# Moving the memory normalisation and the cross-attention K/V projections from the first mixer to the output projection and cross-attention stages

A Trainium2 kernel in Tile, reviewed for correctness before it was run.

## The reference

~~~python
import numpy as np
import jax, jax.numpy as jnp
from jax import lax
D_MODEL = 2048
BATCH = 1
SEQ = 256
DEPTH = 2
HEAD_DIM = 128
ROPE_THETA = 10000.0
NORM_EPS = 1e-6
NEG_INF = -1e30
BIG = 1e9
Q_BLOCK = 128
NSA_HEADS = 4
MLA_HEADS = 6
DIL_HEADS = 6
MIX_WIDTH = (NSA_HEADS + MLA_HEADS + DIL_HEADS) * HEAD_DIM
CMP_LEN = 32
CMP_STRIDE = 16
CMP_HIDDEN = 128
SLC_BLOCK = 64
SLC_TOPK = 16
NSA_WINDOW = 512
Q_LORA = 512
KV_LORA = 512
QK_NOPE = 128
QK_ROPE = 64
V_HEAD = 128
DIL_PATTERNS = ((128, 1), (512, 4), (2048, 16))
MEM_LEN = 256
XATTN_HEADS = 4
XATTN_DIM = XATTN_HEADS * HEAD_DIM
D_FF = 4 * D_MODEL
NSA_Q_W = NSA_HEADS * HEAD_DIM
NSA_KV_W = 6 * HEAD_DIM
NSA_GATE_W = 3 * NSA_HEADS
DIL_W = 3 * DIL_HEADS * HEAD_DIM
IN_SPLITS = (NSA_Q_W, NSA_KV_W, NSA_GATE_W, Q_LORA, KV_LORA, QK_ROPE, DIL_W)
D_IN = NSA_Q_W + NSA_KV_W + NSA_GATE_W + Q_LORA + KV_LORA + QK_ROPE + DIL_W
kernel_name = 'hybrid_nsa_mla_dilated_trunk'
def rms_norm(x, g):
    xf = x.astype(jnp.float32)
    y = xf * lax.rsqrt(jnp.mean(xf * xf, axis=-1, keepdims=True) + NORM_EPS)
    return (y * g.astype(jnp.float32)).astype(x.dtype)
def rope_tables(pos, dim):
    inv = ROPE_THETA ** (-jnp.arange(0, dim, 2, dtype=jnp.float32) / dim)
    ang = pos.astype(jnp.float32)[..., None] * inv
    return jnp.cos(ang), jnp.sin(ang)
def apply_rope(x, cos, sin):
    xf = x.astype(jnp.float32)
    x1, x2 = jnp.split(xf, 2, axis=-1)
    c, s = cos[:, None], sin[:, None]
    return jnp.concatenate([x1 * c - x2 * s, x2 * c + x1 * s], axis=-1).astype(x.dtype)
def heads(t, n):
    B, S, _ = t.shape
    return t.reshape(B, S, n, -1).transpose(0, 2, 1, 3)
def merge_heads(t):
    B, H, S, d = t.shape
    return t.transpose(0, 2, 1, 3).reshape(B, S, H * d)
def banded_attention(q, k, v, window, block=Q_BLOCK):
    L, dh = q.shape[-2], q.shape[-1]
    nb = -(-L // block)
    Lp = nb * block
    n_prev = -(-window // block)
    def to_blocks(t):
        t = jnp.pad(t, [(0, 0)] * (t.ndim - 2) + [(0, Lp - L), (0, 0)])
        return t.reshape(t.shape[:-2] + (nb, block, dh))
    def band(t):
        tp = jnp.pad(t, [(0, 0)] * (t.ndim - 3) + [(n_prev, 0), (0, 0), (0, 0)])
        return jnp.concatenate([tp[..., j:j + nb, :, :] for j in range(n_prev + 1)], axis=-2)
    qb = to_blocks(q)
    kband = band(to_blocks(k))
    vband = band(to_blocks(v))
    qpos = jnp.arange(Lp).reshape(nb, block)[:, :, None]
    kpos = (jnp.arange(nb)[:, None] - n_prev) * block + jnp.arange((n_prev + 1) * block)[None, :]
    dist = qpos - kpos[:, None, :]
    mask = (dist >= 0) & (dist <= window) & (kpos[:, None, :] >= 0)
    s = jnp.einsum('...nqd,...nkd->...nqk', qb, kband, preferred_element_type=jnp.float32) * dh ** -0.5
    s = jnp.where(mask, s, NEG_INF)
    lse = jax.nn.logsumexp(s, axis=-1)
    p = jnp.exp(s - lse[..., None])
    o = jnp.einsum('...nqk,...nkd->...nqd', p.astype(v.dtype), vband)
    o = o.reshape(o.shape[:-3] + (Lp, dh))[..., :L, :]
    lse = lse.reshape(lse.shape[:-2] + (Lp,))[..., :L]
    return o, lse
def causal_attention_blocked(q, k, v):
    B, H, S, dq = q.shape
    nb = S // Q_BLOCK
    qb = q.reshape(B, H, nb, Q_BLOCK, dq).transpose(2, 0, 1, 3, 4)
    kpos = jnp.arange(S)
    def one(args):
        qi, b = args
        s = jnp.einsum('bhqd,bhkd->bhqk', qi, k, preferred_element_type=jnp.float32) * dq ** -0.5
        tq = b * Q_BLOCK + jnp.arange(Q_BLOCK)
        s = jnp.where(kpos[None, :] <= tq[:, None], s, NEG_INF)
        p = jax.nn.softmax(s, axis=-1)
        return jnp.einsum('bhqk,bhkd->bhqd', p.astype(v.dtype), v)
    o = lax.map(one, (qb, jnp.arange(nb)))
    return o.transpose(1, 2, 0, 3, 4).reshape(B, H, S, v.shape[-1])
def nsa_attention(q, kv, gate_logits, positions, cos, sin, cmp_pos_emb, w_ck1, w_ck2, w_cv1, w_cv2):
    B, H, S, dh = q.shape
    k_cr, v_cr, k_sr, v_sr, k_wr, v_wr = jnp.split(kv, 6, axis=-1)
    n_cmp = (S - CMP_LEN) // CMP_STRIDE + 1
    cmp_idx = np.arange(n_cmp)[:, None] * CMP_STRIDE + np.arange(CMP_LEN)[None, :]
    cmp_end = cmp_idx[:, -1]
    def compress(t, w1, w2):
        blk = t[:, cmp_idx] + cmp_pos_emb
        return jax.nn.gelu(blk.reshape(B, n_cmp, CMP_LEN * dh) @ w1) @ w2
    cos_c, sin_c = rope_tables(positions[:, cmp_end], dh)
    k_c = apply_rope(compress(k_cr, w_ck1, w_ck2)[:, None], cos_c, sin_c)[:, 0]
    v_c = compress(v_cr, w_cv1, w_cv2)
    n_slc = S // SLC_BLOCK
    n_sel = min(SLC_TOPK, n_slc)
    k_s = apply_rope(k_sr[:, None], cos, sin)[:, 0].reshape(B, n_slc, SLC_BLOCK, dh)
    v_s = v_sr.reshape(B, n_slc, SLC_BLOCK, dh)
    slc_start = np.arange(n_slc) * SLC_BLOCK
    overlap = ((cmp_idx[:, 0, None] < slc_start[None, :] + SLC_BLOCK) &
               (cmp_end[:, None] >= slc_start[None, :])).astype(np.float32)
    cmp_end_j = jnp.asarray(cmp_end)
    blk_ids = jnp.arange(n_slc)
    bidx = jnp.arange(B)[:, None, None]
    scale = dh ** -0.5
    nqb = S // Q_BLOCK
    qb = q.reshape(B, H, nqb, Q_BLOCK, dh).transpose(2, 0, 1, 3, 4)
    def one(args):
        qi, b = args
        tq = b * Q_BLOCK + jnp.arange(Q_BLOCK)
        s = jnp.einsum('bhqd,bcd->bhqc', qi, k_c, preferred_element_type=jnp.float32) * scale
        cmask = cmp_end_j[None, :] <= tq[:, None]
        p = jnp.where(cmask, jax.nn.softmax(jnp.where(cmask, s, NEG_INF), axis=-1), 0.0)
        o_c = jnp.einsum('bhqc,bcd->bhqd', p.astype(v_c.dtype), v_c)
        imp = jnp.einsum('bhqc,cj->bqj', p, overlap)
        cur = tq // SLC_BLOCK
        forced = (blk_ids[None, :] == 0) | (blk_ids[None, :] == cur[:, None]) | (blk_ids[None, :] == cur[:, None] - 1)
        valid = blk_ids[None, :] <= cur[:, None]
        imp = jnp.where(forced, BIG, jnp.where(valid, imp, -BIG))
        _, sel = lax.top_k(imp, n_sel)
        ks = k_s[bidx, sel]
        vs = v_s[bidx, sel]
        tok = sel[..., None] * SLC_BLOCK + jnp.arange(SLC_BLOCK)
        smask = (tok <= tq[None, :, None, None]).reshape(B, 1, Q_BLOCK, n_sel * SLC_BLOCK)
        s2 = jnp.einsum('bhqd,bqnkd->bhqnk', qi, ks, preferred_element_type=jnp.float32)
        s2 = jnp.where(smask, s2.reshape(B, H, Q_BLOCK, n_sel * SLC_BLOCK) * scale, NEG_INF)
        p2 = jax.nn.softmax(s2, axis=-1).reshape(B, H, Q_BLOCK, n_sel, SLC_BLOCK)
        o_s = jnp.einsum('bhqnk,bqnkd->bhqd', p2.astype(vs.dtype), vs)
        return o_c, o_s
    o_c, o_s = lax.map(one, (qb, jnp.arange(nqb)))
    o_c = o_c.transpose(1, 2, 0, 3, 4).reshape(B, H, S, dh)
    o_s = o_s.transpose(1, 2, 0, 3, 4).reshape(B, H, S, dh)
    k_w = jnp.broadcast_to(apply_rope(k_wr[:, None], cos, sin), (B, H, S, dh))
    v_w = jnp.broadcast_to(v_wr[:, None], (B, H, S, dh))
    o_w, _ = banded_attention(q, k_w, v_w, NSA_WINDOW)
    g = jax.nn.sigmoid(gate_logits).reshape(B, S, H, 3).transpose(0, 2, 1, 3)
    return g[..., 0:1] * o_c + g[..., 1:2] * o_s + g[..., 2:3] * o_w
def dilated_attention(q, k, v):
    B, H, S, dh = q.shape
    outs, lses = [], []
    for window, dil in DIL_PATTERNS:
        L = S // dil
        def sub(t):
            return t.reshape(B, H, L, dil, dh).transpose(0, 1, 3, 2, 4)
        o, lse = banded_attention(sub(q), sub(k), sub(v), window // dil)
        outs.append(o.transpose(0, 1, 3, 2, 4).reshape(B, H, S, dh))
        lses.append(lse.transpose(0, 1, 3, 2).reshape(B, H, S))
    w = jax.nn.softmax(jnp.stack(lses, axis=0), axis=0)
    o = w[0][..., None] * outs[0].astype(jnp.float32) + w[1][..., None] * outs[1].astype(jnp.float32) \
        + w[2][..., None] * outs[2].astype(jnp.float32)
    return o.astype(q.dtype)
def hybrid_mixer(h, positions, cos, sin, cos_r, sin_r, w_in, cmp_pos_emb, w_cmp_k1, w_cmp_k2, w_cmp_v1,
                 w_cmp_v2, g_q_lora, g_kv_lora, w_uq, w_ukv, w_out):
    proj = h @ w_in
    cuts = [int(c) for c in np.cumsum(IN_SPLITS)[:-1]]
    nsa_q, nsa_kv, nsa_g, cq, ckv, kr, dil_qkv = jnp.split(proj, cuts, axis=-1)
    q_a = apply_rope(heads(nsa_q, NSA_HEADS), cos, sin)
    o_a = nsa_attention(q_a, nsa_kv, nsa_g, positions, cos, sin, cmp_pos_emb, w_cmp_k1, w_cmp_k2, w_cmp_v1, w_cmp_v2)
    qm = heads(rms_norm(cq, g_q_lora) @ w_uq, MLA_HEADS)
    q_pe = apply_rope(qm[..., QK_NOPE:], cos_r, sin_r)
    kvm = heads(rms_norm(ckv, g_kv_lora) @ w_ukv, MLA_HEADS)
    k_nope, v_m = kvm[..., :QK_NOPE], kvm[..., QK_NOPE:]
    k_pe = apply_rope(kr[:, None], cos_r, sin_r)
    q_m = jnp.concatenate([qm[..., :QK_NOPE], q_pe], axis=-1)
    k_m = jnp.concatenate([k_nope, jnp.broadcast_to(k_pe, k_nope.shape[:-1] + (QK_ROPE,))], axis=-1)
    o_b = causal_attention_blocked(q_m, k_m, v_m)
    dq, dk, dv = jnp.split(dil_qkv, 3, axis=-1)
    o_c = dilated_attention(apply_rope(heads(dq, DIL_HEADS), cos, sin),
                            apply_rope(heads(dk, DIL_HEADS), cos, sin),
                            heads(dv, DIL_HEADS))
    o = jnp.concatenate([o_a, o_b, o_c], axis=1)
    return merge_heads(o) @ w_out
def memory_cross_attention(h, mem_n, w_xq, w_xkv, w_xo):
    q = heads(h @ w_xq, XATTN_HEADS)
    k, v = jnp.split(mem_n @ w_xkv, 2, axis=-1)
    k, v = heads(k, XATTN_HEADS), heads(v, XATTN_HEADS)
    s = jnp.einsum('bhqd,bhkd->bhqk', q, k, preferred_element_type=jnp.float32) * HEAD_DIM ** -0.5
    p = jax.nn.softmax(s, axis=-1)
    o = jnp.einsum('bhqk,bhkd->bhqd', p.astype(v.dtype), v)
    return merge_heads(o) @ w_xo
def squared_relu_mlp(h, w_up, w_down):
    return jnp.square(jax.nn.relu(h @ w_up)) @ w_down
def setup_inputs(seed: int = 0) -> dict:
    key = jax.random.key(seed)
    keys = list(jax.random.split(key, 32))
    it = iter(keys)
    def w(shape, fan_in):
        return jax.random.normal(next(it), shape, jnp.float32) * fan_in ** -0.5
    def gain(n):
        return 1.0 + 0.05 * jax.random.normal(next(it), (DEPTH, n), jnp.float32)
    x = jax.random.normal(next(it), (BATCH, SEQ, D_MODEL), jnp.float32)
    mem = jax.random.normal(next(it), (BATCH, MEM_LEN, D_MODEL), jnp.float32)
    offset = jax.random.randint(next(it), (BATCH, 1), 0, 4096, dtype=jnp.int32)
    positions = offset + jnp.arange(SEQ, dtype=jnp.int32)[None, :]
    return {
        'x': x,
        'mem': mem,
        'positions': positions,
        'g_mix_pre': gain(D_MODEL),
        'w_in': w((DEPTH, D_MODEL, D_IN), D_MODEL),
        'cmp_pos_emb': w((DEPTH, CMP_LEN, HEAD_DIM), 4),
        'w_cmp_k1': w((DEPTH, CMP_LEN * HEAD_DIM, CMP_HIDDEN), CMP_LEN * HEAD_DIM),
        'w_cmp_k2': w((DEPTH, CMP_HIDDEN, HEAD_DIM), CMP_HIDDEN),
        'w_cmp_v1': w((DEPTH, CMP_LEN * HEAD_DIM, CMP_HIDDEN), CMP_LEN * HEAD_DIM),
        'w_cmp_v2': w((DEPTH, CMP_HIDDEN, HEAD_DIM), CMP_HIDDEN),
        'g_q_lora': gain(Q_LORA),
        'g_kv_lora': gain(KV_LORA),
        'w_uq': w((DEPTH, Q_LORA, MLA_HEADS * (QK_NOPE + QK_ROPE)), Q_LORA),
        'w_ukv': w((DEPTH, KV_LORA, MLA_HEADS * (QK_NOPE + V_HEAD)), KV_LORA),
        'w_out': w((DEPTH, MIX_WIDTH, D_MODEL), MIX_WIDTH),
        'g_mix_post': gain(D_MODEL),
        'g_mem_pre': gain(D_MODEL),
        'g_mem_kv': gain(D_MODEL),
        'w_xq': w((DEPTH, D_MODEL, XATTN_DIM), D_MODEL),
        'w_xkv': w((DEPTH, D_MODEL, 2 * XATTN_DIM), D_MODEL),
        'w_xo': w((DEPTH, XATTN_DIM, D_MODEL), XATTN_DIM),
        'g_mem_post': gain(D_MODEL),
        'g_mlp_pre': gain(D_MODEL),
        'w_up': w((DEPTH, D_MODEL, D_FF), D_MODEL),
        'w_down': w((DEPTH, D_FF, D_MODEL), D_FF),
        'g_mlp_post': gain(D_MODEL),
    }
def reference(x, mem, positions, g_mix_pre, w_in, cmp_pos_emb, w_cmp_k1, w_cmp_k2, w_cmp_v1, w_cmp_v2,
              g_q_lora, g_kv_lora, w_uq, w_ukv, w_out, g_mix_post, g_mem_pre, g_mem_kv, w_xq, w_xkv, w_xo,
              g_mem_post, g_mlp_pre, w_up, w_down, g_mlp_post):
    cos, sin = rope_tables(positions, HEAD_DIM)
    cos_r, sin_r = rope_tables(positions, QK_ROPE)
    h = x
    for l in range(DEPTH):
        y = hybrid_mixer(rms_norm(h, g_mix_pre[l]), positions, cos, sin, cos_r, sin_r, w_in[l], cmp_pos_emb[l],
                         w_cmp_k1[l], w_cmp_k2[l], w_cmp_v1[l], w_cmp_v2[l], g_q_lora[l], g_kv_lora[l],
                         w_uq[l], w_ukv[l], w_out[l])
        h = h + rms_norm(y, g_mix_post[l])
        y = memory_cross_attention(rms_norm(h, g_mem_pre[l]), rms_norm(mem, g_mem_kv[l]), w_xq[l], w_xkv[l], w_xo[l])
        h = h + rms_norm(y, g_mem_post[l])
        y = squared_relu_mlp(rms_norm(h, g_mlp_pre[l]), w_up[l], w_down[l])
        h = h + rms_norm(y, g_mlp_post[l])
    return h
_drawn_inputs = setup_inputs
def setup_inputs(seed=0):
    import zlib
    import numpy as np
    out = dict(_drawn_inputs(seed))
    spreads = {}
    factors = {'g_q_lora': 3.583}
    for name, (base, spread) in spreads.items():
        noise = np.random.default_rng([zlib.crc32(name.encode()), seed]).standard_normal(out[name].shape)
        drawn = base * np.exp(spread * noise) if base else spread * noise
        out[name] = __import__('jax').numpy.asarray(drawn.astype(out[name].dtype))
    for name, factor in factors.items():
        out[name] = (out[name] * factor).astype(out[name].dtype)
    return out
~~~

## The kernel before

This version passed the check below.

Parts that the change does not touch are left out, as marked.

~~~python
import heapq
import math
from contextlib import ExitStack
import numpy as np
import concourse.bass as bass
import concourse.tile as tile
from concourse import mybir
from concourse._compat import with_exitstack
from concourse.masks import make_identity
F32 = mybir.dt.float32
F32R = mybir.dt.float32r
I32 = mybir.dt.int32
AF = mybir.ActivationFunctionType
OP = mybir.AluOpType
AX = mybir.AxisListType
D = 2048
S = 256
DEPTH = 2
DFF = 8192
EPS = 1e-6
NEG = -1e30
SC = 128 ** -0.5
SC_MLA = 192 ** -0.5
NCMP = 15
C_Q, C_KV, C_CQ, C_CKV, C_KR, C_DQ, C_DK, C_DV = 0, 512, 1292, 1804, 2316, 2380, 3148, 3916
# ... lines 26 to 73 left out
AP = bass.AP
# ... lines 75 to 86 left out
class Gen:
    WBUF = 8
    RAW = 5
    AHEAD = 7
    LAG = 1.2
    TB = 45
    MARGIN = 0.3
    WARM = 7
    T_MORE = 30.0
    T_TAB = 30.0
    def __init__(self, ctx, tc, io):
# ... lines 98 to 106 left out
        self.const = ctx.enter_context(tc.tile_pool(name="const", bufs=1))
        self.rawp = ctx.enter_context(tc.tile_pool(name="raw", bufs=self.RAW))
        self.wp = ctx.enter_context(tc.tile_pool(name="w", bufs=self.WBUF))
        self.xp = ctx.enter_context(tc.tile_pool(name="xt", bufs=4))
        self.tp = ctx.enter_context(tc.tile_pool(name="t", bufs=self.TB))
        self.sp = ctx.enter_context(tc.tile_pool(name="s", bufs=40))
        self.pp = ctx.enter_context(tc.tile_pool(name="ps", bufs=8, space=bass.MemoryType.PSUM))
        ctx.enter_context(tc.manual_schedule())
    def tt(self, shape=(512,), dt=F32):
        self.seq += 1
        return self.tp.tile([128] + list(shape), dt, tag="t", name=f"t{self.seq}")
    def st(self, n=16):
        self.seq += 1
        return self.sp.tile([128, 16], F32, tag="s", name=f"s{self.seq}")
    def ps(self):
        self.seq += 1
        return self.pp.tile([128, 512], F32, tag="ps", name=f"p{self.seq}")
# ... lines 124 to 131 left out
    def track(self, part, name, a, k):
# ... lines 133 to 173 left out
        for x in outs:
            for b in blocks(x):
                self.rd[b] = end + lat
    def spawn(self, gen, delay=0.0):
        self.seq += 1
        heapq.heappush(self.heap, (self.t + delay, self.seq, gen))
# ... lines 180 to 193 left out
    def tick(self):
        self.pump()
        self.run_side()
    def require(self, flag):
        n = 0
        while flag not in self.ready:
# ... lines 200 to 203 left out
            assert n < 2000, flag
    def wait(self, *flags):
        while not all(f in self.ready for f in flags):
            yield 0.3
    def plan(self, w, r0, kts, c0, n, gain=None, passes=1, dma=None, order=None):
        us = []
        ks = order if order is not None else list(range(kts))
# ... lines 211 to 226 left out
    def load(self, u):
        self.seq += 1
        u.raw = self.rawp.tile([128, 2, 512], F32, tag="raw", name=f"r{self.seq}")
# ... lines 230 to 234 left out
    def convert(self, u):
        nc = self.nc
        self.seq += 1
        u.h = self.wp.tile([128, 2, 512], F32R, tag="wh", name=f"h{self.seq}")
        u.l = self.wp.tile([128, 2, 512], F32R, tag="wl", name=f"l{self.seq}")
# ... lines 240 to 291 left out
    def mm3(self, o, ah, al, bh, bl, first, last):
# ... lines 293 to 295 left out
        mm(o, al, bh, start=False, stop=last, skip_group_check=True)
    def gemm_a(self, panel, lhs, tbs=(0, 1), banks=None):
        n = panel.n
        if banks is None:
# ... lines 300 to 314 left out
        return banks
    def gemm_b(self, panel, nblk, mov):
        banks = [self.ps() for _ in range((nblk + 1) // 2)]
        total = sum(u.nk for u in panel.units)
# ... lines 319 to 335 left out
        return banks
    def gemm_w(self, panel, nblk, mov, both):
        banks = [self.ps() for _ in range(nblk)]
        total = sum(u.nk for u in panel.units)
# ... lines 340 to 396 left out
    def setup(self):
        nc, io = self.nc, self.io
        c = self.const
        self.cst = c.tile([128, K_END], F32, name="cst")
        graw, graw3 = self.tt()[:, :128], self.tt()[:, :128]
        graw2 = self.tt()[:, :128]
        self.gT = c.tile([128, 208], F32, name="gT")
        self.junk = c.tile([128, 512], F32, name="junk")
# ... lines 405 to 426 left out
        posi = c.tile([128, 4], I32, name="posi")
# ... lines 428 to 446 left out
        self.spawn(more())
    def g_index(self, which, l):
        return {"mix": 0, "mem": 32, "kv": 64, "mlp": 96}[which] + 16 * l
    def g_lora(self, which, l):
# ... lines 451 to 453 left out
    def tables(self):
        nc, c = self.nc, self.const
        posf = c.tile([128, 4], F32, name="posf")
# ... lines 457 to 460 left out
        W = 192
# ... lines 462 to 489 left out
        self.cos = c.tile([128, 3, 128], F32, name="cosd")
        self.sin = c.tile([128, 3, 128], F32, name="sind")
        self.cos_r = c.tile([128, 2, 64], F32, name="cosr")
        self.sin_r = c.tile([128, 2, 64], F32, name="sinr")
# ... lines 494 to 506 left out
    def new_xt(self):
        self.seq += 1
        self.XT = [self.xp.tile([128, 4, 2, 256], F32R, tag="xt", name=f"xt{self.seq}_{c}") for c in range(4)]
# ... lines 510 to 512 left out
    def xlhs(self, ep):
        XT = self.XT
# ... lines 515 to 519 left out
    def xmov(self):
        XT = self.XT
        return lambda kt: (XT[kt // 4][:, kt % 4, 0, :], XT[kt // 4][:, kt % 4, 1, :])
    def xboth(self):
        XT = self.XT
# ... lines 525 to 609 left out
    def transpose_group(self, srcs, parts=128):
# ... lines 611 to 615 left out
        n = len(srcs) * 128
        nc.scalar.activation(t.rearrange("p a b -> p (a b)")[:parts, :n], b[:parts, :n], AF.Copy)
        return t
    def scores(self, terms, mask, scale, gate=None):
# ... lines 620 to 633 left out
        nc.vector.reciprocal(m[:, 6:8], m[:, 4:6])
        if gate is not None:
            nc.vector.tensor_mul(m[:, 6:8], m[:, 6:8], gate)
        for qb, (a, z) in enumerate(((0, 128), (128, 384))):
            nc.vector.tensor_scalar(e[:, a:z], e[:, a:z], m[:, 6 + qb:7 + qb], None, op0=OP.mult)
        return e
    def probs_t(self, e):
# ... lines 641 to 644 left out
        p = self.tt()
        nc.scalar.activation(p[:, :384], b[:, :384], AF.Copy)
        return p
    def split_out(self, o, key):
        t = self.tt((2, 256), F32R)
        self.nc.scalar.activation(t[:, 0, :], o, AF.Copy)
        self.nc.vector.tensor_sub(t[:, 1, :], o, t[:, 0, :].bitcast(F32))
        self.OT[key] = t
        self.ready.add(("o", self.layer, key))
    def pv(self, o, p, v, first, last):
        mm = self.nc.tensor.matmul
# ... lines 656 to 665 left out
        yield 0.3
    def lane(self, gens):
        for g in gens:
            yield from g
    def plan_layer(self, l):
        io, P = self.io, {}
        w = io["w_in"][l]
        gm = self.g_index("mix", l)
        pl = lambda c0, n, passes=1: self.plan(w, 0, 16, c0, n, gain=gm, passes=passes)
        P["cq"] = pl(C_CQ, 512, 2 if l else 1)
        P["ckv"] = pl(C_CKV, 512)
        P["krq"] = pl(C_KR, 448)
        if l == 0:
            for m in range(DEPTH):
                gk = self.g_index("kv", m)
                P["xk", m] = self.plan(io["w_xkv"][m], 0, 16, 0, 512, gain=gk)
                P["xv", m] = self.plan(io["w_xkv"][m], 0, 16, 512, 512, gain=gk)
        wq = io["w_uq"][l]
        def strided(off, width, cnt, step):
            def f(v):
                out = []
                for k in range(2):
                    src = v[:, k, off - off % step:off - off % step + cnt * step] \
                        .rearrange("p (h d) -> p h d", d=step)[:, :, off % step:off % step + width]
                    sel = lambda t, k=k: t[:, k, :cnt * width].rearrange("p (h d) -> p h d", d=width)
                    out.append((sel, src))
                return out
            return f
        gq, gk = self.g_lora("q", l), self.g_lora("kv", l)
        P["uqp"] = self.plan(wq, 0, 4, 0, 384, gain=gq, dma=strided(128, 64, 6, 192))
        P["uqn0"] = self.plan(wq, 0, 4, 0, 384, gain=gq, dma=strided(0, 128, 3, 192))
        P["uqn1"] = self.plan(wq, 0, 4, 0, 384, gain=gq, dma=strided(576, 128, 3, 192))
        for i in range(3):
            P["ukv", i] = self.plan(io["w_ukv"][l], 0, 4, 512 * i, 512, gain=gk)
        P["kc"] = pl(C_KV, 384)
        P["vs"] = pl(C_KV + 384, 396)
        us = []
        for r in range(0, 32, 4):
            d = []
            for j, nm in enumerate(("w_cmp_k1", "w_cmp_v1")):
                src = io[nm][l][r * 128:(r + 4) * 128, :].rearrange("(r p) n -> p r n", p=128)
                d.append((lambda t, j=j: t.rearrange("p a b -> p (a b)").rearrange("p (r j n) -> p r j n", j=2, n=128)[:, :, j, :], src))
            u = Unit(d, 2, 512, None, 1)
            u.kt = r
            us.append(u)
        self.units += us
        P["cmp"] = us
        P["nq"] = pl(C_Q, 512)
        P["dk0"], P["dv0"] = pl(C_DK, 384), pl(C_DV, 384)
        P["dq1"], P["dk1"], P["dv1"] = pl(C_DQ + 384, 384), pl(C_DK + 384, 384), pl(C_DV + 384, 384)
        order = [4, 6, 8, 0, 2, 10, 12, 14]
        ko = [k for o in order for k in (o, o + 1)]
        for p in range(4):
            P["wo", p] = self.plan(io["w_out"][l], 0, 16, 512 * p, 512, order=ko, passes=2 if p == 3 else 1)
        P["xq"] = self.plan(io["w_xq"][l], 0, 16, 0, 512, gain=self.g_index("mem", l), passes=2)
        for p in range(4):
            P["xo", p] = self.plan(io["w_xo"][l], 0, 4, 512 * p, 512, passes=2)
        gu = self.g_index("mlp", l)
        for q in range(4):
            for p in range(4):
                P["up", 4 * q + p] = self.plan(io["w_up"][l], 0, 16, 512 * (4 * q + p), 512, gain=gu,
                                               passes=2 if q + p == 0 else 1)
            for p in range(4):
                P["dn", q, p] = self.plan(io["w_down"][l], 2048 * q, 16, 512 * p, 512, passes=2 if q + p == 6 else 1)
        xo = [u for p in range(4) for u in P["xo", p].units]
        for p in ([P["cq"]] if l else []) + [P["xq"], P["up", 0]]:
            for i in self.ON_POOL:
                p.units[i].pool = True
        for i in self.XO_POOL:
            xo[i].pool = True
        return P
    UPD_POOL = (3,)
    ON_POOL = (5,)
    XO_POOL = (1, 3, 5)
    def proj_evac(self, bank, n, tb, rs, ep):
        self.require(("rs", ep, tb))
        t = self.tt()
        self.nc.scalar.activation(t[:, :n], bank[:, :n], AF.Copy, scale=rs[:, tb:tb + 1])
        return t
    def lora_norm(self, t, tb, name, tiles):
# ... lines 746 to 757 left out
        for j in range(2):
            nc.scalar.activation(tiles[0][j][:, :, a], v[:, 2 * j:2 * j + 2, :], AF.Copy)
        for j in range(2):
            nc.vector.tensor_sub(tiles[1][j][:, :, a], v[:, 2 * j:2 * j + 2, :],
                                 tiles[0][j][:, :, a].bitcast(F32))
        self.ready.add((name, self.layer, tb))
        yield 0.1
    def split_tiles(self):
        return [[self.tt((2, 256), F32R) for _ in range(2)] for _ in range(2)]
    def mem_norm(self):
        nc = self.nc
        m = self.io["mem"][0]
        mt = [[self.tt() for _ in range(4)] for _ in range(2)]
        for tb in range(2):
# ... lines 772 to 784 left out
        yield self.when(mt[1][3])
        self.MT = []
        for j in range(8):
            b = self.ps()
            for k in range(2):
                kt = 2 * j + k
                for tb in range(2):
                    nc.tensor.transpose(b[:, k * 256 + tb * 128:k * 256 + tb * 128 + 128],
                                        mt[tb][kt // 4][:, (kt % 4) * 128:(kt % 4) * 128 + 128], self.ident)
            h, lo = self.tt((2, 256), F32R), self.tt((2, 256), F32R)
            hv, lv = h.rearrange("p a b -> p (a b)"), lo.rearrange("p a b -> p (a b)")
            nc.scalar.activation(hv, b, AF.Copy)
            nc.vector.tensor_sub(lv, b, hv.bitcast(F32))
            self.MT.append((h, lo))
            self.ready.add(("mem", j))
            yield 1.2
    def cross_kv(self, P):
        nc = self.nc
        self.KV = []
        def mov(kt):
            self.require(("mem", kt // 2))
            h, lo = self.MT[kt // 2]
            return h[:, kt % 2, :], lo[:, kt % 2, :]
        def lhs(kt, tb):
            h, lo = self.MT[kt // 2]
            a = slice(tb * 128, tb * 128 + 128)
            return h[:, kt % 2, a], lo[:, kt % 2, a]
        for m in range(DEPTH):
            banks = self.gemm_b(P["xk", m], 4, mov)
            K = []
            for b in banks:
                t = self.tt((2, 256))
                nc.scalar.activation(t.rearrange("p a b -> p (a b)"), b, AF.Copy)
                K.append(t)
            banks = self.gemm_a(P["xv", m], lhs)
            V = []
            for tb in range(2):
                t = self.tt()
                nc.scalar.activation(t, banks[tb], AF.Copy)
                V.append(t)
            self.KV.append((K, V))
        self.MT = None
    def mixer(self, l, P):
        nc = self.nc
        self.layer = l
        ep, rs = self.ep, self.rs
        lhs = self.xlhs(ep)
        self.OT = {}
        caus = self.cst[:, K_CAUS:K_CAUS + 384]
        dilm = self.cst[:, K_DIL:K_DIL + 384]
        L = {}
        cqT = self.split_tiles()
        b = {} if l else self.gemm_a(P["cq"], lhs)
        for tb in range(2):
            if l:
                b = self.gemm_a(P["cq"], lhs, (tb,))
            def cq_task(b=b, tb=tb):
                yield from self.wait(("rs", ep, tb))
                t = self.proj_evac(b[tb], 512, tb, rs, ep)
                yield from self.lora_norm(t, tb, "cq", cqT)
            self.spawn(cq_task())
            if l == 0 and tb == 0:
                self.spawn(self.mem_norm())
        ckT = self.split_tiles()
        b = self.gemm_a(P["ckv"], lhs)
        for tb in range(2):
            t = self.proj_evac(b[tb], 512, tb, rs, ep)
            self.spawn(self.lora_norm(t, tb, "ckv", ckT))
        b = self.gemm_a(P["krq"], lhs)
        krq = [self.proj_evac(b[tb], 448, tb, rs, ep) for tb in range(2)]
        qd0 = {}
        kpe = self.tt((2, 128))
        def krq_task():
            yield from self.wait("tables")
            for tb in range(2):
                a, av = self.rope(krq[tb][:, 64:448].rearrange("p (h d) -> p h d", d=128), self.cos[:, tb, :],
                                  self.sin[:, tb, :], 3, 128)
                k, kv = self.rope(krq[tb][:, 0:64].rearrange("p (h d) -> p h d", d=64), self.cos_r[:, tb, :],
                                  self.sin_r[:, tb, :], 1, 64)
                nc.vector.tensor_copy(k[:, 64:128], k[:, 0:64])
                yield self.when(a, k)
                qd0[tb] = self.transpose_group([a[:, j * 128:j * 128 + 128] for j in range(3)])
                bk = self.ps()
                nc.tensor.transpose(bk[:, :128], k[:, :128], self.ident)
                nc.scalar.activation(kpe[:, tb, :], bk[:, :128], AF.Copy)
                yield 0.5
            self.ready.add(("krq", l))
        self.spawn(krq_task())
        if l == 0:
            self.cross_kv(P)
        def low_lhs(T, name):
            def f(kt, tb):
                self.require((name, l, tb))
                a = slice(tb * 128, tb * 128 + 128)
                return T[0][kt // 2][:, kt % 2, a], T[1][kt // 2][:, kt % 2, a]
            return f
        def low_mov(T, name):
            def f(kt):
                self.require((name, l, 0))
                self.require((name, l, 1))
                return T[0][kt // 2][:, kt % 2, :], T[1][kt // 2][:, kt % 2, :]
            return f
        b = self.gemm_a(P["uqp"], low_lhs(cqT, "cq"))
        qpe = {}
        qp_raw = []
        for tb in range(2):
            t = self.tt()
            nc.scalar.activation(t[:, :384], b[tb][:, :384], AF.Copy)
            qp_raw.append(t)
        def qpe_task():
            yield from self.wait("tables")
            for tb in range(2):
                a, av = self.rope(qp_raw[tb][:, :384].rearrange("p (h d) -> p h d", d=64), self.cos_r[:, tb, :],
# ... lines 898 to 900 left out
                yield 0.3
            self.ready.add(("qpe", l))
        self.spawn(qpe_task())
        qn, kn, vm = [], [], []
        def pair_evac(b, n):
            t = self.tt((2, 256))
            nc.scalar.activation(t.rearrange("p a b -> p (a b)")[:, :n], b[:, :n], AF.Copy)
            return t
        for i in range(2):
            b = self.gemm_b(P["uqn%d" % i], 3, low_mov(cqT, "cq"))
            qn.append(pair_evac(b[0], 512))
            qn.append(pair_evac(b[1], 256))
        qn_of = {0: (0, 0), 1: (0, 1), 2: (1, 0), 3: (2, 0), 4: (2, 1), 5: (3, 0)}
        cqT = None
        mv, lh = low_mov(ckT, "ckv"), low_lhs(ckT, "ckv")
        for i in range(3):
            pn = P["ukv", i]
            bk, bv = self.ps(), self.ps()
            for u in pn.units:
                h, lo = self.use(u)
                for k in range(2):
# ... lines 922 to 924 left out
                    for j in range(2):
                        o = bk[:, j * 256:j * 256 + 256]
                        c = slice(j * 256, j * 256 + 128)
                        nc.tensor.matmul(o, h[:, k, c], xh, start=f and j == 0, stop=False, skip_group_check=True)
                        nc.tensor.matmul(o, h[:, k, c], xl, start=False, stop=False, skip_group_check=True)
                        nc.tensor.matmul(o, lo[:, k, c], xh, start=False, stop=z and j == 1, skip_group_check=True)
                    for tb in range(2):
                        sh, sl = lh(kt, tb)
                        hv = h[:, k, :].rearrange("p (j e d) -> p j e d", j=2, e=2)[:, :, 1, :]
                        lv = lo[:, k, :].rearrange("p (j e d) -> p j e d", j=2, e=2)[:, :, 1, :]
                        o = bv[:, tb * 256:tb * 256 + 256].rearrange("p (j d) -> p j d", j=2)
                        self.mm3(o, sh, sl, hv, lv, f and tb == 0, z and tb == 1)
                    if k == 1:
                        self.drop(u)
                    self.tick()
            kn.append(pair_evac(bk, 512))
            vm.append(pair_evac(bv, 512))
            self.ready.add(("ukv", l, i))
        ckT = None
        def mla_head(hd):
            yield from self.wait(("ukv", l, hd // 2), ("qpe", l), ("krq", l))
            qt, qi = qn_of[hd]
            yield self.when(qn[qt], kn[hd // 2], qpe[0], qpe[1], kpe)
            hf = 64 * (hd % 2)
            tn = (lambda tb: qn[qt][:, qi, tb * 128:tb * 128 + 128],
                  lambda kb: kn[hd // 2][:, hd % 2, kb * 128:kb * 128 + 128])
            tp = (lambda tb: qpe[tb][hf:hf + 64, hd // 2, :], lambda kb: kpe[hf:hf + 64, kb, :])
            v = lambda kb: vm[hd // 2][:, kb, (hd % 2) * 128:(hd % 2) * 128 + 128]
# ... lines 953 to 957 left out
        X = {}
# ... lines 959 to 989 left out
        def ks_task():
            yield from self.wait("tables")
            for tb in range(2):
                g = gt[tb][:, 0:12]
# ... lines 994 to 1017 left out
        X = None
# ... lines 1019 to 1022 left out
        def cmp2():
# ... lines 1024 to 1047 left out
            nc.scalar.activation(kk[0:15, 0:128], bk[0:15, 0:128], AF.Copy)
            yield from self.wait("tables")
            a, av = self.rope(kk[0:15, 0:128].rearrange("p (h d) -> p h d", d=128), self.cos[0:15, 2, :],
                              self.sin[0:15, 2, :], 1, 128, slice(0, 15))
# ... lines 1052 to 1062 left out
        def nq_task():
# ... lines 1064 to 1069 left out
            self.ready.add(("nqT", l))
            yield from self.wait(("cmp", l))
            yield self.when(nqT[0], nqT[1], cm["k"], cm["v"])
            bs = self.ps()
# ... lines 1074 to 1103 left out
            for tb in range(2):
                nc.tensor.transpose(bt[:, tb * 128:tb * 128 + 128], pp[:, 0, tb * 128:tb * 128 + 128], self.ident)
            nc.scalar.activation(pp[:, 1, :], bt[:, 0:256], AF.Copy)
            pc["t"] = pp[:, 1, :]
            self.ready.add(("pc", l))
        self.spawn(nq_task())
        def nsa_head(hd):
            yield from self.wait(("nqT", l), ("kT", l))
            gb = self.st()
            yield self.when(*[t[b] for t in (nqT, kT) for b in range(2)])
            for br in range(2):
                for tb in range(2):
                    nc.vector.tensor_copy(gb[:, 2 * br + tb:2 * br + tb + 1], gt[tb][:, 3 * hd + 1 + br:3 * hd + 2 + br])
            q = lambda tb: nqT[tb][:, hd, :]
            es = []
            for br in range(2):
                es.append(self.scores([(q, lambda kb, br=br: kT[kb][:, br, :])], caus, SC, gate=gb[:, 2 * br:2 * br + 2]))
                yield 1.0
            ps_ = []
            for br in range(2):
                yield self.when(es[br])
                ps_.append(self.probs_t(es[br]))
            yield from self.wait(("pc", l))
            yield self.when(ps_[0], ps_[1], pc["t"])
            o = self.ps()[:, :256]
            self.pv(o, ps_[0], lambda kb: vs[kb][:, 0:128], True, False)
            self.pv(o, ps_[1], lambda kb: vs[kb][:, 256:384], False, False)
            nc.tensor.matmul(o, cm["v"][32 * hd:32 * hd + 15, :], pc["t"][32 * hd:32 * hd + 15, :], start=False, stop=True)
            self.split_out(o, hd)
            yield 0.3
        self.spawn(self.lane([nsa_head(h) for h in (0, 2)]))
        self.spawn(self.lane([nsa_head(h) for h in (1, 3)]), 2.5)
        def rot_task(raw, out, flag):
            for tb in range(2):
# ... lines 1138 to 1141 left out
                yield 0.3
            self.ready.add(flag)
        def dil_head(g, j, qT, kTd, v):
            yield from self.wait(("dq", l, g), ("dk", l, g), ("dv", l, g))
            yield self.when(*[t[b] for t in (qT, kTd, v) for b in range(2)])
            yield from self.head(10 + 3 * g + j, [(lambda tb: qT[tb][:, j, :], lambda kb: kTd[kb][:, j, :])],
                                 lambda kb: v[kb][:, j * 128:j * 128 + 128], dilm, SC, 0)
        qT = qd0
        self.ready.add(("dq", l, 0))
        for g in range(2):
            kTd, v = {}, {}
            if g:
                qT = {}
                b = self.gemm_a(P["dq1"], lhs)
                raw = [self.proj_evac(b[tb], 384, tb, rs, ep) for tb in range(2)]
                self.spawn(rot_task(raw, qT, ("dq", l, 1)))
            b = self.gemm_a(P["dk%d" % g], lhs)
            raw = [self.proj_evac(b[tb], 384, tb, rs, ep) for tb in range(2)]
            self.spawn(rot_task(raw, kTd, ("dk", l, g)))
            b = self.gemm_a(P["dv%d" % g], lhs)
            for tb in range(2):
                v[tb] = self.proj_evac(b[tb], 384, tb, rs, ep)
            self.ready.add(("dv", l, g))
            self.spawn(self.lane([dil_head(g, j, qT, kTd, v) for j in (0, 2)]))
            self.spawn(self.lane([dil_head(g, 1, qT, kTd, v)]), 2.0)
        raw = kTd = v = qT = None
        post = self.load_post("g_mix_post", l)
        def olhs(kt, tb):
            self.require(("o", l, kt))
            t = self.OT[kt]
            a = slice(tb * 128, tb * 128 + 128)
            return t[:, 0, a], t[:, 1, a]
        self.out_proj([P["wo", p] for p in range(4)], olhs, post)
        self.OT = None
    def out_proj(self, panels, lhs, post):
        ssq = [self.st(), self.st()]
        yg = [[None] * 4, [None] * 4]
        for p in range(3):
            b = self.gemm_a(panels[p], lhs)
            for tb in range(2):
                yg[tb][p] = self.y_evac(b[tb], post[p], ssq[tb][:, p:p + 1])
        XT = self.new_xt()
        for tb in range(2):
            self.part_mean(ssq[tb], 1.0 / D)
        for tb in range(2):
            b = self.gemm_a(panels[3], lhs, (tb,))
            yg[tb][3] = self.y_evac(b[tb], post[3], ssq[tb][:, 3:4])
            self.spawn(self.chain(tb, yg[tb], ssq[tb], XT, self.rs, self.ep))
            self.run_side()
    def xattn(self, l, P):
        nc = self.nc
        self.layer = l
        ep, rs = self.ep, self.rs
        lhs = self.xlhs(ep)
        K, V = self.KV[l]
        OH = [[self.tt((4, 128), F32R) for _ in range(2)] for _ in range(2)]
        def att(tb, bank):
            q = self.tt()
            nc.scalar.activation(q, bank, AF.Copy)
            yield self.when(q)
            qT = self.transpose_group([q[:, j * 128:j * 128 + 128] for j in range(4)])
            yield from self.wait(("rs", ep, tb))
            yield self.when(qT)
            sr = self.st()
            nc.vector.tensor_scalar(sr[:, 0:1], rs[:, tb:tb + 1], SC, None, op0=OP.mult)
            E, B = [], []
            m = self.st()
            for pr in range(2):
                b = self.ps()
                for j in range(2):
                    nc.tensor.matmul(b[:, j * 256:j * 256 + 256], qT[:, 2 * pr + j, :],
                                     K[pr][:, j, :], start=True, stop=True)
                B.append(b)
            for pr in range(2):
                a = slice(2 * pr, 2 * pr + 2)
# ... lines 1217 to 1220 left out
                for j in range(2):
                    h = 2 * pr + j
                    nc.scalar.activation(e[:, j, :], B[pr][:, j * 256:j * 256 + 256], AF.Exp, scale=sr[:, 0:1],
                                         bias=m[:, 4 + h:5 + h], accum_out=m[:, 8 + h:9 + h])
                E.append(e)
            for pr in range(2):
                a = slice(8 + 2 * pr, 10 + 2 * pr)
# ... lines 1228 to 1230 left out
                    nc.vector.tensor_scalar(E[pr][:, j, :], E[pr][:, j, :], m[:, h:h + 1], None, op0=OP.mult)
            PT = []
            for pr in range(2):
                yield self.when(E[pr])
                b = self.ps()
                for j in range(2):
                    for mb in range(2):
                        nc.tensor.transpose(b[:, (2 * j + mb) * 128:(2 * j + mb) * 128 + 128],
                                            E[pr][:, j, mb * 128:mb * 128 + 128], self.ident)
                t = self.tt((2, 2, 128))
                nc.scalar.activation(t.rearrange("p a b c -> p (a b c)"), b, AF.Copy)
                PT.append(t)
            yield self.when(*PT)
            o = self.ps()
            for h in range(4):
                for mb in range(2):
                    nc.tensor.matmul(o[:, h * 128:h * 128 + 128], V[mb][:, h * 128:h * 128 + 128],
                                     PT[h // 2][:, h % 2, mb, :], start=(mb == 0), stop=(mb == 1))
            hv = OH[tb][0].rearrange("p a b -> p (a b)")
            nc.scalar.activation(hv, o, AF.Copy)
            nc.vector.tensor_sub(OH[tb][1].rearrange("p a b -> p (a b)"), o, hv.bitcast(F32))
            self.ready.add(("xo", l, tb))
        for tb in range(2):
            b = self.gemm_a(P["xq"], lhs, (tb,))
            self.spawn(att(tb, b[tb]))
            self.run_side()
        post = self.load_post("g_mem_post", l)
        XT = self.new_xt()
        for tb in range(2):
            self.require(("xo", l, tb))
            ssq = self.st()
            yg = []
            for p in range(4):
                b = self.gemm_a(P["xo", p], lambda kt, t: (OH[t][0][:, kt, :], OH[t][1][:, kt, :]), (tb,))
                yg.append(self.y_evac(b[tb], post[p], ssq[:, p:p + 1]))
                if p == 2:
                    self.part_mean(ssq, 1.0 / D)
            self.spawn(self.chain(tb, yg, ssq, XT, self.rs, self.ep, late=14.0))
            self.run_side()
        self.KV[l] = None
    def mlp(self, l, P, last):
        nc = self.nc
        ep, rs = self.ep, self.rs
        lhs, mov, both = self.xlhs(ep), self.xmov(), self.xboth()
        y = [[None] * 4, [None] * 4]
        ssq = [self.st(), self.st()]
        def relu2(banks, pair):
            r = self.tt((2, 256))
            for j in range(2):
                nc.scalar.activation(r[:, j, :], banks[j][:, 256:512], AF.Copy)
            for j in range(2):
                nc.vector.tensor_add(r[:, j, :], banks[j][:, 0:256], r[:, j, :])
            nc.vector.scalar_tensor_tensor(r, r, 0.0, r, op0=OP.max, op1=OP.mult)
            h, lo = pair
            nc.scalar.activation(h, r, AF.Copy)
            nc.vector.tensor_sub(lo, r, h.bitcast(F32))
        def relu2_t(tb, bank, pairs):
# ... lines 1288 to 1296 left out
            for j in range(2):
                nc.scalar.activation(pairs[j][0][:, :, a], v[:, 2 * j:2 * j + 2, :], AF.Copy)
            for j in range(2):
                h, lo = pairs[j]
                nc.vector.tensor_sub(lo[:, :, a], v[:, 2 * j:2 * j + 2, :], h[:, :, a].bitcast(F32))
            self.ready.add(("up0", l, tb))
        for q in range(4):
            hid = []
            for p in range(4):
                pairs = [(self.tt((2, 256), F32R), self.tt((2, 256), F32R)) for _ in range(2)]
                hid += pairs
                if q + p == 0:
                    for tb in range(2):
                        b = self.gemm_a(P["up", 0], lhs, (tb,))
                        self.spawn(relu2_t(tb, b[tb], pairs))
                        self.run_side()
                else:
                    banks = self.gemm_w(P["up", 4 * q + p], 4, mov, both)
                    for j in range(2):
                        relu2(banks[2 * j:2 * j + 2], pairs[j])
            if q == 3:
                post = self.load_post("g_mlp_post", l)
                XT = None if last else self.new_xt()
                r2 = self.st()
# ... lines 1321 to 1323 left out
            def hlhs(kt, tb):
                if q == 0:
                    self.require(("up0", l, tb))
                h, lo = hid[kt // 2]
                a = slice(tb * 128, tb * 128 + 128)
                return h[:, kt % 2, a], lo[:, kt % 2, a]
            def evac(tb, p, bank):
                if q == 0:
                    y[tb][p] = self.tt()
                    nc.scalar.activation(y[tb][p], bank, AF.Copy)
                else:
                    nc.vector.tensor_add(y[tb][p], y[tb][p], bank)
                if q == 3:
                    self.square_sum(y[tb][p], ssq[tb][:, p:p + 1])
                    yg = self.tt()
                    nc.vector.tensor_mul(yg, y[tb][p], post[p])
                    y[tb][p] = yg
            for p in range(4):
                if q == 3 and p == 3:
                    for tb in range(2):
                        self.part_mean(ssq[tb], r2[:, 2 + tb:3 + tb])
                    for tb in range(2):
                        b = self.gemm_a(P["dn", q, p], hlhs, (tb,))
                        evac(tb, p, b[tb])
                        self.spawn(self.chain(tb, y[tb], ssq[tb], XT, self.rs, self.ep, r2, late=8.0))
                        self.run_side()
                else:
                    b = self.gemm_a(P["dn", q, p], hlhs)
                    for tb in range(2):
                        evac(tb, p, b[tb])
    def run(self):
        plans = []
        for l in range(DEPTH):
            plans.append(self.plan_layer(l))
        XT = self.new_xt()
        self.XT0 = (XT, self.rs, self.ep)
        self.setup()
        self.XT = XT
        self.run_side()
        for l in range(DEPTH):
            self.mixer(l, plans[l])
            self.xattn(l, plans[l])
            self.mlp(l, plans[l], l == DEPTH - 1)
        while self.heap:
            self.t = max(self.t + 0.02, self.heap[0][0])
            self.run_side()
@with_exitstack
def trunk_kernel(ctx: ExitStack, tc: tile.TileContext, io):
    Gen(ctx, tc, io).run()
_INS = ["x", "mem", "positions", "g_mix_pre", "w_in", "cmp_pos_emb", "w_cmp_k1", "w_cmp_k2", "w_cmp_v1", "w_cmp_v2",
        "g_q_lora", "g_kv_lora", "w_uq", "w_ukv", "w_out", "g_mix_post", "g_mem_pre", "g_mem_kv", "w_xq", "w_xkv",
        "w_xo", "g_mem_post", "g_mlp_pre", "w_up", "w_down", "g_mlp_post"]
_OUTS = [((1, S, D), "float32")]
def kernel(**inputs):
    import concourse.bacc as _bacc
    from concourse.bass_utils import run_bass_kernel_spmd as _run
    nc = _bacc.Bacc("TRN2", target_bir_lowering=False, num_devices=1, dynamic_dma_scratch_size=2048)
    arrays, io = {}, {}
    data = {name: np.ascontiguousarray(inputs[name]) for name in _INS}
    data["cst"] = shape_constants()
    for name, a in data.items():
        arrays[f"in_{name}_dram"] = a
        io[name] = nc.dram_tensor(f"in_{name}_dram", a.shape, mybir.dt.from_np(a.dtype), kind="ExternalInput").ap()
    for i, (shape, dtype) in enumerate(_OUTS):
        io["out"] = nc.dram_tensor(f"out_{i}_dram", shape, mybir.dt.from_np(np.dtype(dtype)), kind="ExternalOutput").ap()
# ... lines 1389 to 1393 left out
~~~

## The change

The memory normalisation and the K/V panels of both layers used to run early in layer 0's mixer, and their eight K/V tiles stayed resident through it. The change starts `mem_norm` as a side task of layer 0's output projection. Layer 0's K panel is placed before the cross-attention query panel, its V panel after it, and layer 1's pair after the output panels. That gives TensorE dense work while norm chains and softmax run, and the weight plan is reordered so that streaming still matches use.

~~~diff
--- before.py
+++ after.py
@@ -674,13 +674,8 @@
         pl = lambda c0, n, passes=1: self.plan(w, 0, 16, c0, n, gain=gm, passes=passes)
         P["cq"] = pl(C_CQ, 512, 2 if l else 1)
         P["ckv"] = pl(C_CKV, 512)
         P["krq"] = pl(C_KR, 448)
-        if l == 0:
-            for m in range(DEPTH):
-                gk = self.g_index("kv", m)
-                P["xk", m] = self.plan(io["w_xkv"][m], 0, 16, 0, 512, gain=gk)
-                P["xv", m] = self.plan(io["w_xkv"][m], 0, 16, 512, 512, gain=gk)
         wq = io["w_uq"][l]
         def strided(off, width, cnt, step):
             def f(v):
                 out = []
@@ -716,11 +711,19 @@
         order = [4, 6, 8, 0, 2, 10, 12, 14]
         ko = [k for o in order for k in (o, o + 1)]
         for p in range(4):
             P["wo", p] = self.plan(io["w_out"][l], 0, 16, 512 * p, 512, order=ko, passes=2 if p == 3 else 1)
+        xkv = lambda j, m: self.plan(io["w_xkv"][m], 0, 16, 512 * j, 512, gain=self.g_index("kv", m))
+        if l == 0:
+            P["xk", 0] = xkv(0, 0)
         P["xq"] = self.plan(io["w_xq"][l], 0, 16, 0, 512, gain=self.g_index("mem", l), passes=2)
+        if l == 0:
+            P["xv", 0] = xkv(1, 0)
         for p in range(4):
             P["xo", p] = self.plan(io["w_xo"][l], 0, 4, 512 * p, 512, passes=2)
+        if l == 0:
+            for m in range(1, DEPTH):
+                P["xk", m], P["xv", m] = xkv(0, m), xkv(1, m)
         gu = self.g_index("mlp", l)
         for q in range(4):
             for p in range(4):
                 P["up", 4 * q + p] = self.plan(io["w_up"][l], 0, 16, 512 * (4 * q + p), 512, gain=gu,
@@ -797,34 +800,32 @@
             nc.vector.tensor_sub(lv, b, hv.bitcast(F32))
             self.MT.append((h, lo))
             self.ready.add(("mem", j))
             yield 1.2
-    def cross_kv(self, P):
-        nc = self.nc
-        self.KV = []
+    def cross_k(self, P, m):
         def mov(kt):
             self.require(("mem", kt // 2))
             h, lo = self.MT[kt // 2]
             return h[:, kt % 2, :], lo[:, kt % 2, :]
+        K = self.KV[m][0]
+        for b in self.gemm_b(P["xk", m], 4, mov):
+            t = self.tt((2, 256))
+            self.nc.scalar.activation(t.rearrange("p a b -> p (a b)"), b, AF.Copy)
+            K.append(t)
+        self.ready.add(("xk", m))
+    def cross_v(self, P, m):
         def lhs(kt, tb):
+            self.require(("mem", kt // 2))
             h, lo = self.MT[kt // 2]
             a = slice(tb * 128, tb * 128 + 128)
             return h[:, kt % 2, a], lo[:, kt % 2, a]
-        for m in range(DEPTH):
-            banks = self.gemm_b(P["xk", m], 4, mov)
-            K = []
-            for b in banks:
-                t = self.tt((2, 256))
-                nc.scalar.activation(t.rearrange("p a b -> p (a b)"), b, AF.Copy)
-                K.append(t)
-            banks = self.gemm_a(P["xv", m], lhs)
-            V = []
-            for tb in range(2):
-                t = self.tt()
-                nc.scalar.activation(t, banks[tb], AF.Copy)
-                V.append(t)
-            self.KV.append((K, V))
-        self.MT = None
+        banks = self.gemm_a(P["xv", m], lhs)
+        V = self.KV[m][1]
+        for tb in range(2):
+            t = self.tt()
+            self.nc.scalar.activation(t, banks[tb], AF.Copy)
+            V.append(t)
+        self.ready.add(("xv", m))
     def mixer(self, l, P):
         nc = self.nc
         self.layer = l
         ep, rs = self.ep, self.rs
@@ -842,10 +843,8 @@
                 yield from self.wait(("rs", ep, tb))
                 t = self.proj_evac(b[tb], 512, tb, rs, ep)
                 yield from self.lora_norm(t, tb, "cq", cqT)
             self.spawn(cq_task())
-            if l == 0 and tb == 0:
-                self.spawn(self.mem_norm())
         ckT = self.split_tiles()
         b = self.gemm_a(P["ckv"], lhs)
         for tb in range(2):
             t = self.proj_evac(b[tb], 512, tb, rs, ep)
@@ -869,10 +868,8 @@
                 nc.scalar.activation(kpe[:, tb, :], bk[:, :128], AF.Copy)
                 yield 0.5
             self.ready.add(("krq", l))
         self.spawn(krq_task())
-        if l == 0:
-            self.cross_kv(P)
         def low_lhs(T, name):
             def f(kt, tb):
                 self.require((name, l, tb))
                 a = slice(tb * 128, tb * 128 + 128)
@@ -1170,14 +1167,16 @@
             self.require(("o", l, kt))
             t = self.OT[kt]
             a = slice(tb * 128, tb * 128 + 128)
             return t[:, 0, a], t[:, 1, a]
-        self.out_proj([P["wo", p] for p in range(4)], olhs, post)
+        self.out_proj([P["wo", p] for p in range(4)], olhs, post, self.mem_norm if l == 0 else None)
         self.OT = None
-    def out_proj(self, panels, lhs, post):
+    def out_proj(self, panels, lhs, post, aside=None):
         ssq = [self.st(), self.st()]
         yg = [[None] * 4, [None] * 4]
         for p in range(3):
+            if p == 1 and aside is not None:
+                self.spawn(aside())
             b = self.gemm_a(panels[p], lhs)
             for tb in range(2):
                 yg[tb][p] = self.y_evac(b[tb], post[p], ssq[tb][:, p:p + 1])
         XT = self.new_xt()
@@ -1199,10 +1198,10 @@
             q = self.tt()
             nc.scalar.activation(q, bank, AF.Copy)
             yield self.when(q)
             qT = self.transpose_group([q[:, j * 128:j * 128 + 128] for j in range(4)])
-            yield from self.wait(("rs", ep, tb))
-            yield self.when(qT)
+            yield from self.wait(("rs", ep, tb), ("xk", l))
+            yield self.when(qT, *K)
             sr = self.st()
             nc.vector.tensor_scalar(sr[:, 0:1], rs[:, tb:tb + 1], SC, None, op0=OP.mult)
             E, B = [], []
             m = self.st()
@@ -1239,9 +1238,10 @@
                                             E[pr][:, j, mb * 128:mb * 128 + 128], self.ident)
                 t = self.tt((2, 2, 128))
                 nc.scalar.activation(t.rearrange("p a b c -> p (a b c)"), b, AF.Copy)
                 PT.append(t)
-            yield self.when(*PT)
+            yield from self.wait(("xv", l))
+            yield self.when(*PT, *V)
             o = self.ps()
             for h in range(4):
                 for mb in range(2):
                     nc.tensor.matmul(o[:, h * 128:h * 128 + 128], V[mb][:, h * 128:h * 128 + 128],
@@ -1249,12 +1249,16 @@
             hv = OH[tb][0].rearrange("p a b -> p (a b)")
             nc.scalar.activation(hv, o, AF.Copy)
             nc.vector.tensor_sub(OH[tb][1].rearrange("p a b -> p (a b)"), o, hv.bitcast(F32))
             self.ready.add(("xo", l, tb))
+        if l == 0:
+            self.cross_k(P, 0)
         for tb in range(2):
             b = self.gemm_a(P["xq"], lhs, (tb,))
             self.spawn(att(tb, b[tb]))
             self.run_side()
+        if l == 0:
+            self.cross_v(P, 0)
         post = self.load_post("g_mem_post", l)
         XT = self.new_xt()
         for tb in range(2):
             self.require(("xo", l, tb))
@@ -1266,9 +1270,14 @@
                 if p == 2:
                     self.part_mean(ssq, 1.0 / D)
             self.spawn(self.chain(tb, yg, ssq, XT, self.rs, self.ep, late=14.0))
             self.run_side()
-        self.KV[l] = None
+        self.KV[l] = K = V = None
+        if l == 0:
+            for m in range(1, DEPTH):
+                self.cross_k(P, m)
+                self.cross_v(P, m)
+            self.MT = None
     def mlp(self, l, P, last):
         nc = self.nc
         ep, rs = self.ep, self.rs
         lhs, mov, both = self.xlhs(ep), self.xmov(), self.xboth()
@@ -1354,8 +1363,9 @@
     def run(self):
         plans = []
         for l in range(DEPTH):
             plans.append(self.plan_layer(l))
+        self.KV = [([], []) for _ in range(DEPTH)]
         XT = self.new_xt()
         self.XT0 = (XT, self.rs, self.ep)
         self.setup()
         self.XT = XT
~~~

## The check

The check is the build for the chip, then a run in the instruction-level simulator with its race detector on. The run must end, and the outputs must be finite and agree with the reference within bounds. The ways it can end:

A. it passes
B. a data race: two accesses to the same memory (SBUF, PSUM or DRAM) that nothing orders, a PSUM bank conflict among them
C. a semaphore race: a wait that different increments can meet, or an increment or clear that is not ordered with a wait and can change what the wait sees
D. deadlock or hang: instructions wait on each other for ever, whether the build finds the cycle, the simulator stops, or the run times out
E. NaN or inf turns up in an output or on the way
F. wrong values: finite, but they differ from the reference by more than the check allows
G. a read of memory that was never written or still holds another tile's data, or an access out of bounds
H. the build refuses the kernel: no space, an operand or instruction that the hardware rules do not allow, or a check of the builder such as low-precision accumulation
I. the chip stops the program with an error

## The review, before the run

**Weight stream.** The plan order is now `wo0..3, xk0, xq, xv0, xo0..3, xk1, xv1, up`. Use follows it: `out_proj`, `cross_k(P, 0)`, both `xq` passes, `cross_v(P, 0)`, `xo`, then the loop over `m`. The two-pass `xq` and `xo` each still hold eight units, which equals `WBUF`. Safe.

**K and V handover.** `K, V = self.KV[l]` binds lists that are filled in place. `att` waits for `("xk", l)` before `*K`, and for `("xv", l)` before `*V`. `cross_v(P, 0)` is emitted before `self.require(("xo", l, tb))`, so that requirement can be met. Layer 1's flags are set during layer 0. `K = V = None` runs after both `att` generators have set `xo`. Safe.

**Memory tiles.** `mov` and the new line in `lhs` both require `("mem", kt // 2)`. `self.MT = None` comes after the last panel. Safe.

**PSUM.** `cross_k` and `cross_v` each hold two banks. `att` needs two score banks, then one for transposes, and all are consumed before it waits for V. Slots must end at the last access rather than with the Python name. In `mlp`, old `banks` (4) and `b` (2) are still named when `gemm_w` opens four more, which would be ten of eight in a version that passed. Eight banks suffice.

**XT, numerics, layouts.** XT still turns over after its last reader. The K/V arithmetic, gains and shapes are unchanged. Tile's dependency tracking orders the accesses, so races are unlikely.

**The "t" pool, `TB = 45`.** This is the place that deserves the least trust. Each slot is 2 KiB.
- The token-major residual is not shown, but it needs 256×2048 fp32, which is 16 KiB per partition.
- The listed pools take 90 (t) + 20 (raw) + 64 (w) + 32 (xt) + 2.5 (s) KiB. Of the 224 KiB the Trainium skill's SBUF page gives, less 2 KiB of DMA scratch, about 13.5 KiB is left for constants.
- The residual does not fit there. XT cannot carry it either, since its four buffers hold only one generation. It almost surely occupies eight "t" slots.

Live "t" tiles in layer 0's `out_proj`:
- Residual: 8.
- `self.OT`: 16. Every `wo` panel reads all 16 heads, so they live into panel 3's second pass.
- `post`: presumably four tiles, each freed after its panel's evacuation.
- `yg`: two more after each panel.
- Memory: eight `mt` tiles at first. Each `j` adds an `h, lo` pair, and every second `j` retires two `mt` tiles, ending at 16 `MT` tiles. Those must survive until `cross_v(P, 1)`, far past `out_proj`.

When `mem_norm` is spawned at `p == 1`, the count is 8 + 16 + 3 + 2 = 29. The complete `MT` brings it to 45, and the next evacuation's `yg` tile makes 46. If `mem_norm` ends during panel 2 instead, the count is 8 + 16 + 2 + 4 + 16 = 46 at the last `lo`. After panel 2 it would be 8 + 16 + 1 + 6 + 16 = 47. Eight `j` steps at `yield 1.2` finish well before three panels of 96 matmuls each.

The old version held 8 K/V tiles here instead of 16 `MT` tiles, about 41 at the same stage, so it fitted.

Under `tc.manual_schedule()` the blocked write sits ahead of the evacuations and weight conversions on its engine. The tiles that could free a slot are `OT`, released only by panel 3's second pass, and that pass needs those conversions. Nothing releases a slot, and the build would find the cycle.

Two things could rescue it: a residual stored outside this pool, or a scheduler free to run panel 3 past the blocked write. The `xattn` stage itself peaks near 40 and fits.

Chances: A 27, B 2, C 1, D 61, E 1, F 3, G 2, H 3, I 0.

Forecast: D

## The result

The version deadlocked.

~~~text
DeadlockException: Deadlock detected!
Tile t878_4187 (needed by I-4189, InstTensorTensor from kernel.py::63) is waiting for a slot of tag 't' of pool 't' (bufs=45); all of that tag's slots are held by t10_93, t11_94, t12_95, t13_96, t279_1523, t292_1572, t309_1658, t322_1708, t352_1809, t364_1871, t556_2758, t559_2767, t632_3062, t635_3071, t652_3157, t657_3177, t680_3267, t6_89, t742_3586, t743_3588, t770_3697, t777_3715, t793_3789, t797_3816, t798_3819, t7_90, t834_4020, t835_4023, t843_4063, t844_4064, t847_4078, t848_4079, t853_4099, t854_4100, t857_4114, t858_4115, t863_4135, t864_4136, t867_4150, t868_4151, t873_4171, t874_4 [cut]
Tile r881_4200 (needed by I-4201, InstDMACopy from kernel.py::63) is waiting for a slot of tag 'raw' of pool 'raw' (bufs=5); all of that tag's slots are held by r839_4038, r841_4056, r851_4092, r861_4128, r871_4164.
If the tiles on a line above must be live at the same time, raise bufs= for their tag or give some of them another tag.
  line 1399, in kernel: with tile.TileContext(nc) as tc:
~~~

## The repair

A later version passed the same check. Against the failing version:

~~~diff
--- before.py
+++ after.py
@@ -1168,19 +1168,19 @@
             t = self.OT[kt]
             a = slice(tb * 128, tb * 128 + 128)
             return t[:, 0, a], t[:, 1, a]
         self.out_proj([P["wo", p] for p in range(4)], olhs, post, self.mem_norm if l == 0 else None)
         self.OT = None
     def out_proj(self, panels, lhs, post, aside=None):
         ssq = [self.st(), self.st()]
         yg = [[None] * 4, [None] * 4]
         for p in range(3):
-            if p == 1 and aside is not None:
+            if p == 2 and aside is not None:
                 self.spawn(aside())
             b = self.gemm_a(panels[p], lhs)
             for tb in range(2):
                 yg[tb][p] = self.y_evac(b[tb], post[p], ssq[tb][:, p:p + 1])
         XT = self.new_xt()
         for tb in range(2):
             self.part_mean(ssq[tb], 1.0 / D)
         for tb in range(2):
             b = self.gemm_a(panels[3], lhs, (tb,))
~~~

## Why

**Fault.** `mem_norm` is spawned under `if p == 1 and aside is not None:` in `out_proj`, and its 16 output tiles must now live until `cross_v(P, 1)` at the end of layer 0's `xattn`, where `self.MT = None` stands. They share `TB = 45` slots with everything `out_proj` keeps alive.

**Reading the message.** The held list, sorted by name, breaks off within its 42nd entry.
- `t6` to `t13` (six of the eight printed) fit the eight residual tiles.
- From 843 on, adjacent pairs start at 843, 847, 853, 857, 863, 867 and 873. The alternating steps of 4 and 6 put the next pair at 877, 878. `h, lo = self.tt((2, 256), F32R), self.tt((2, 256), F32R)` yields exactly eight such pairs. So the waiter `t878_4187`, needed by an `InstTensorTensor`, is most likely the `lo` of trip `j = 7`, written by `tensor_sub`.
- The three cut entries are then most likely `t877`, `t8` and `t9`.
- The other 22 names equal 16 `self.OT` tiles plus 6. Six is four `yg` and two `post`, the state during panel 2.

The sum is 8 + 15 + 16 + 4 + 2 = 45 held, and `t878` is the 46th. During panel 1 it would have been 8 + 16 + 16 + 2 + 3 = 45, which fits.

**Order.** The residual, the `OT` tiles, two panels of `yg`, `post` and the first 15 memory tiles are all written before `t878`. What would release them comes after `t878` in the code. The next `post` tile goes with panel 2's evacuation, which itself needs a new `t` tile queued behind `t878`. `OT` goes with panel 3's second pass, `yg` with the chains, and the memory tiles with `cross_v(P, 1)`.

Panel 3 needs weights still to be converted. `r881_4200` is numbered after `t878` and waits for five raw tiles that earlier loads filled. The natural reading is that the work that would free them, the weight conversion, sits behind the blocked subtraction. Most of `convert` is left out, so that link is inferred.

**Repair.** One line changes: `if p == 1 and aside is not None:` becomes `if p == 2 and aside is not None:`. The side task starts one panel later, so its last pairs are presumably emitted about one panel later too. That would be around panel 3, where the last reads of `OT` happen and where the first chain releases `yg`. Sixteen slots open there as the second pass proceeds. Panel 3 is also planned with `passes=2`, so its eight units fill `WBUF`. Once they are converted, TensorE may be able to finish the pass without help from the blocked engine.

The repaired version passes the whole check, so the cycle is gone and not merely hidden. But the cure works by timing. `TB` is still 45, and no line bounds the live set. Had the last pair been written before any `OT` tile was released, the count would be 46 or 47 again. The cure rests on when the generator emits each `yield 1.2` step. More slots, as the tool suggests, would be the direct alternative; whether SBUF has room is not shown (not run).

**Not settled.** The 22 middle tiles are identified by count, not by name. The repaired build's peak, and where each pair lands in it, are not printed.

## On a chip

The build stops with `DeadlockException` on leaving the `TileContext`, so no program reaches the chip. This is not the checker being overly strict: by the tool's list and the code as far as it is shown, the writes in their given order need a 46th slot before anything can release one.

## The review in hindsight

The forecast was right, and the deciding step was the live count of the "t" pool. One of its branches, "8 + 16 + 2 + 4 + 16 = 46 at the last `lo`", matches the tool message: the waiter's number fits the second half of the eighth memory pair. The assumption that the residual occupies eight "t" slots is supported by `t6` to `t13`, of which six are printed.

Two steps were looser than they needed to be. The review said the tiles that could free a slot are `OT`, but panel 2's evacuation would also free a `post` tile. That does not help, because the same evacuation needs a "t" tile queued behind the waiter; the review should have closed this explicitly.

It also gave 16 memory tiles only for the finished set. Trip `j = 6` already reaches 16, with 14 outputs and two `mt` tiles still to be read. The transposes of `j = 7` can lift that wait, so it does not deadlock by itself.

## What to carry to other kernels

When a change moves a tile's producer or its last reader, recount the live tiles of the shared tag at every point in between, including tiles owned by code the diff never touches. Here eight K/V tiles became sixteen raw operands held across a stage already near its limit, and one tile too many stopped the build. For each holder, find the instruction that releases it and ask whether that instruction needs a slot of the same tag, or sits behind the waiter on its engine. A repair that only shifts when a side task starts keeps the same ceiling, so the count must be redone after any later change in timing.
